# A change to a kernel

A Trainium2 kernel in raw Bass. Each change is traced through the code before it is run; then its result is given, and at the end why.

## The inputs

From the reference program:

~~~python
D_MODEL = 2048
BATCH = 1
SEQ = 256
DEPTH = 1
N_MIXERS = 3
GRID_W = 64
BRANCH_W = D_MODEL
NORM_EPS = 1e-6
POOL_WINDOWS = (2, 4, 8, 16)
N_POOL_GROUPS = 4
POOL_GROUP_DIM = BRANCH_W // N_POOL_GROUPS
GLA_HEADS = 4
GLA_KEY_W = D_MODEL // 2
GLA_VAL_W = BRANCH_W
GLA_DK = GLA_KEY_W // GLA_HEADS
GLA_DV = GLA_VAL_W // GLA_HEADS
GLA_LOWRANK = 16
GLA_TAU = 16.0
GLA_CHUNK = 64
ATTN_HEAD_DIM = 128
ATTN_HEADS = BRANCH_W // ATTN_HEAD_DIM
ATTN_KV_HEADS = 4
ATTN_GROUP = ATTN_HEADS // ATTN_KV_HEADS
ATTN_Q_W = ATTN_HEADS * ATTN_HEAD_DIM
ATTN_KV_W = ATTN_KV_HEADS * ATTN_HEAD_DIM
ATTN_BLOCK = 128
ROPE_AXIS_DIM = ATTN_HEAD_DIM // 2
ROPE_THETA = 10000.0
DEPTH_2 = 2
CHUNK = 64
N_MIXERS_2 = 2
EPS = 1e-6
A_HEADS = 16
A_HEAD_DIM = 128
A_INNER = A_HEADS * A_HEAD_DIM
CONV_K = 4
B_HEADS = 16
B_HEAD_DIM = 128
B_INNER = B_HEADS * B_HEAD_DIM
LEFT_CHUNKS = 8
BAND = (LEFT_CHUNKS + 1) * CHUNK
REL_CLIP = 256
_drawn_inputs = setup_inputs
def setup_inputs(seed=0):
    out = dict(first_inputs(seed))
    for name, value in second_inputs(seed + 1).items():
        if name != "x":
            out[name + "_2"] = value
    return out
def setup_inputs(seed=0):
    import zlib
    import numpy as np
    out = dict(_drawn_inputs(seed))
    spreads = {}
    factors = {'b_mod': 3.402,
     'norm_w_2': 3.201,
     'a_out_norm_w_2': 5.351,
     'b_q_norm_w_2': 8.0,
     'b_k_norm_w_2': 8.0}
    for name, (base, spread) in spreads.items():
        noise = np.random.default_rng([zlib.crc32(name.encode()), seed]).standard_normal(out[name].shape)
        drawn = base * np.exp(spread * noise) if base else spread * noise
        out[name] = __import__('jax').numpy.asarray(drawn.astype(out[name].dtype))
    for name, factor in factors.items():
        out[name] = (out[name] * factor).astype(out[name].dtype)
    return out
~~~

## The kernel

This version passes the check below. Parts that the changes do not touch are left out, as marked.

~~~python
from contextlib import ExitStack
import numpy as np
import concourse.bass as bass
from concourse import mybir
F32 = mybir.dt.float32
F32R = mybir.dt.float32r
ACT = mybir.ActivationFunctionType
ALU = mybir.AluOpType
P = 128
D = 2048
T = 256
KT = D // P
GC = 512
GM = GC // P
SLAB_K = 2
SLABS = KT // SLAB_K
RAW_SLOTS = 4
HL_SLOTS = 8
AHEAD = 15
EPS = 1e-6
HEADS = 16
CHUNK = 64
BATCH = 4
WINDOWS = (2, 4, 8, 16)
PAD = 8
REL = 2 * T + 1
MASKED = -3e38
MOD_SLOTS = 4
U_SLOTS = 8
REACH = T // 2 + PAD
PAIRS = BATCH * (T + P)
GATES = 2 * KT
G_GRP, G_WOUT, G_A, G_AOUT, G_B, G_BOUT, G_END = 0, 4, 8, 24, 28, 44, 48
# ... lines 34 to 40 stand in the diff
O_H = KT
O_Z = O_H + 4
O_A = O_Z + KT
O_AO = O_A + 4
O_B = O_AO + KT
T_A = O_Z
T_B = T_A + 4
V_BMOD, V_PSC, V_FG, V_NW0, V_NW1, V_CONV = 0, 48, 64, 80, 96, 112
V_ONW, V_QNW, V_KNW, V_ALOG, V_DTB, V_END = 304, 305, 306, 307, 323, 339
C_ID, C_GT, C_ONE, C_UP, C_BD, C_M1, C_M2, C_END = 0, 128, 256, 384, 640, 768, 896, 1024
class Num:
    def __init__(self, c, var=None, mul=0):
        self.c, self.var, self.mul = c, var, mul
    def __add__(self, k):
        return Num(self.c + k, self.var, self.mul)
    def times(self, k):
        return Num(self.c * k, self.var, self.mul * k)
    @property
    def v(self):
        return self.c if self.var is None or self.mul == 0 else self.var * self.mul + self.c
class Own:
    def __init__(self, main):
        self.main, self.count, self.steps, self.loop_of = main, {}, [], None
    def also(self, sem):
        self.count[sem.name] = self.count.get(sem.name, Num(0)) + 1
        return sem
    def up(self, sem):
        self.also(sem)
        self.steps.append((sem, self.count[sem.name]))
        return sem
    def last(self, k=1):
        sem, n = self.steps[-k]
        return sem, n.v
    def reset(self):
        self.steps = [(self.main, self.count[self.main.name])]
    def enter(self, i, per):
        for s, k in per.items():
            self.count[s.name] = Num(self.count.get(s.name, Num(0)).c, i, k)
        self.loop_of = (dict(self.count), per)
        self.reset()
    def leave(self, times):
        was, per = self.loop_of
        rose = {n: self.count[n].c - was.get(n, Num(0)).c for n in self.count}
        told = {s.name: k for s, k in per.items()}
        assert {n: k for n, k in rose.items() if k} == told, (rose, told)
        for n in self.count:
            self.count[n] = Num(was[n].c + was[n].mul * times)
        self.reset()
def slab_of(g):
    return g.times(SLABS) + (N_WOUT - G_WOUT * SLABS)
def scale_at(kt):
    return kt if kt < 5 else kt + 4 + (kt > 6)
# ... lines 93 to 99 stand in the diff
    return max(k for k in range(i) if MOD_SLOT[k] == MOD_SLOT[i])
def program(nc, weights, mod_w, x_t, c_d, vecs_d, consts_d, window_d, w_ab_d, bias_d, out_d):
    ctx = ExitStack()
    with ctx:
        top = [nc.sbuf_base + (-nc.sbuf_base) % 64]
        def at(name, shape, dtype, offset=None):
            size = int(np.prod(shape[1:])) * 4
            if offset is None:
                offset = top[0]
                top[0] += size + (-size) % 32
            return nc.alloc_sbuf_tensor_at(name, shape, dtype, offset=offset)
        def sem(name):
            return ctx.enter_context(nc.semaphore(name))
        raw = at("raw", [P, RAW_SLOTS, SLAB_K * GC], F32)
        w_hi_at = top[0]
        w_hi = at("w_hi", [P, HL_SLOTS, SLAB_K * GC], F32R)
        w_lo_at = top[0]
        w_lo = at("w_lo", [P, HL_SLOTS, SLAB_K * GC], F32R)
        a_at = top[0]
        a_hi = at("a_hi", [P, KT, T], F32R)
        a_lo = at("a_lo", [P, KT, T], F32R)
        b_at = top[0]
        b_hi = at("b_hi", [P, KT, T], F32R)
        b_lo = at("b_lo", [P, KT, T], F32R)
        vo_at = top[0]
        vo = at("vo", [P, KT, T], F32)
        x_at = top[0]
        xres = at("xres", [P, KT, T], F32)
        t0_at = top[0]
        t0 = at("t0", [P, 8 * REACH], F32)
        t1 = at("t1", [P, 4 * T], F32)
        t2 = at("t2", [P, 4 * T], F32)
        t34_at = top[0]
        t3 = at("t3", [P, 4 * T], F32)
        t4 = at("t4", [P, 4 * T], F32)
        vecs = at("vecs", [P, V_END], F32)
        consts = at("consts", [P, C_END], F32)
        roots = at("roots", [P, T + 2], F32)
        r1 = roots[:, 0:T]
        r2 = at("r2", [P, T], F32)
        ones_r = at("ones_r", [P, P], F32R)
        gains = at("gains", [P, KT], F32)
        gate_half = at("gate_half", [P, KT], F32)
        modv = at("modv", [P, 3 * KT], F32)
        small = at("small", [P, 4], F32)
        r_tok = at("r_tok", [P, 2], F32)
        decay = at("decay", [P, 2 * HEADS], F32)
        beta = at("beta", [P, 2 * HEADS], F32)
        ab_t = at("ab_t", [P, 5, 2 * HEADS], F32)
        beta_now = at("beta_now", [P, 2, BATCH], F32)
        row_max = at("row_max", [P, 2, BATCH], F32)
        row_sum = at("row_sum", [P, 2, BATCH], F32)
# ... lines 152 to 204 left out
        s_opnd = sem("s_opnd")
        s_tmp = sem("s_tmp")
        s_rnd = sem("s_rnd")
        s_mod = [sem(f"s_mod{i}") for i in range(MOD_SLOTS + 2)]
        s_mod_used = sem("s_mod_used")
# ... lines 210 to 218 left out
        s_pool = sem("s_pool")
# ... lines 220 to 250 left out
        s_em = sem("s_em")
        s_kk = sem("s_kk")
        s_qk = sem("s_qk")
        s_l = sem("s_l")
        s_a = sem("s_a")
        s_ld = [sem("s_ld0"), sem("s_ld1")]
        s_ad = [sem("s_ad0"), sem("s_ad1")]
        s_blk = sem("s_blk")
        s_inv = sem("s_inv")
        s_invd = sem("s_invd")
        s_gains = sem("s_gains")
        s_scaled = sem("s_scaled")
        s_taps = sem("s_taps")
        s_zr = sem("s_zr")
        s_res = sem("s_res")
        s_rt = sem("s_rt")
        s_rtok = sem("s_rtok")
        s_qs = sem("s_qs")
        s_zbr = sem("s_zbr")
        s_xd = sem("s_xd")
        s_xb = sem("s_xb")
        s_vt = sem("s_vt")
        s_lx = [sem("s_lx0"), sem("s_lx1")]
        s_ax = [sem("s_ax0"), sem("s_ax1")]
        s_cx = [sem("s_cx0"), sem("s_cx1")]
        s_dense = sem("s_dense")
        s_solve_pe = sem("s_solve_pe")
        s_solve_act = sem("s_solve_act")
        s_solve_dve = sem("s_solve_dve")
        s_on = sem("s_on")
        s_zs = sem("s_zs")
        s_ones = sem("s_ones")
        s_sqh = sem("s_sqh")
        s_sql = sem("s_sql")
        s_bx = sem("s_bx")
        s_biased = sem("s_biased")
        s_bias = sem("s_bias")
        s_bn = sem("s_bn")
        s_score = sem("s_score")
        s_max = sem("s_max")
        s_prob = sem("s_prob")
        s_pn = sem("s_pn")
        s_pt = sem("s_pt")
        s_ptc_act = sem("s_ptc_act")
        s_ptc_dve = sem("s_ptc_dve")
        s_vn = sem("s_vn")
        s_pv = sem("s_pv")
        s_zb = sem("s_zb")
        s_y = sem("s_y")
        block = ctx.enter_context(nc.Block())
        @block.sync
        def _(sp):
# ... lines 303 to 312 stand in the diff
            def u_piece(kt, half):
                slot = 2 * (kt % 4) + half
                if kt >= 4:
                    sp.wait_ge(s_u_used[half], kt - 3)
                row = (2 * kt + half) * P
                sp.dma_start(u_ring[:, slot], weights[row:row + P, :]).then_inc(s_u[slot], 16)
            def land(q, slot):
                sp.dma_start(raw[:, slot], weights[bass.ds((q + U_PIECES).times(P).v, P), :]
                             ).then_inc(s_raw[slot], 16)
            def piece(q):
                if q >= RAW_SLOTS:
                    sp.wait_ge(s_lo, q - RAW_SLOTS + 1)
                land(Num(q), q % RAW_SLOTS)
            for kt in range(KT):
                if kt != 5:
                    mod_block(scale_at(kt))
                if kt < 4:
                    sp.dma_start(xres[:, 4 * kt:4 * kt + 4], x_t[:, 4 * kt:4 * kt + 4]).then_inc(s_x[kt], 16)
                u_piece(kt, 0)
                if kt == 4:
                    for k in range(4):
                        mod_block(shift_at(k))
                    mod_block(scale_at(5))
                u_piece(kt, 1)
                if kt == 6:
# ... lines 338 to 350 stand in the diff
                with sp.Fori(a // 4, b // 4) as i:
                    for k in range(4):
                        sp.wait_ge(s_lo, Num(k - 3, i, 4).v)
                        land(Num(k, i, 4), k)
            middle = slab_of(Num(G_A + 9)).c + AHEAD + SLABS + 1
            slabs_between(56, middle)
            sp.wait_ge(s_inv, 1)
            for k, tile in enumerate((inv, inv_t)):
                for half in range(2):
                    for b in range(4):
                        at_ = (half * 4 + b) * HEADS
                        dst = inv_d[k][32 * b:32 * b + 32, half].rearrange("s h t -> h s t")
                        sp.dma_start(dst, tile[at_:at_ + HEADS]).then_inc(s_invd, 16)
                    m = middle + 2 * k + half
                    sp.wait_ge(s_lo, m - RAW_SLOTS + 1)
                    land(Num(m), m % RAW_SLOTS)
            slabs_between(middle + 4, N_SLABS)
            for j in range(4):
                sp.wait_ge(s_y, j + 1)
                sp.dma_start(out_d[:, 4 * j:4 * j + 4], vo[:, 4 * j:4 * j + 4]).then_inc(s_outs[j], 16)
            for j in range(4):
                sp.wait_ge(s_outs[j], 16)
        @block.gpsimd
        def _(pool):
            pool.memset(small[:, 0:1], EPS).then_inc(s_eps, 1)
            pool.memset(small[:, 1:2], -0.5 * float(np.log(P))).then_inc(s_eps, 1)
            pool.wait_ge(s_silu_c, 1)
            pool.dma_start(consts[:], consts_d).then_inc(s_con, 16)
            pool.wait_ge(s_stat, 1)
            pool.dma_start(window[:], window_d).then_inc(s_window, 16)
            def x_again(j):
                pool.dma_start(xres[:, 4 * j:4 * j + 4], x_t[:, 4 * j:4 * j + 4]).then_inc(s_x_again[j], 16)
            for k in range(GATES):
                slot = GATE_SLOT[k]
                if k < 4:
                    if k == 0:
                        pool.wait_ge(s_u_sum, 1)
                    pool.wait_ge(s_hu, 4 * k + 4)
                    pool.wait_ge(s_tmp, 4 * k + 4)
                else:
                    pool.wait_ge(s_gate, max(m for m in range(k) if GATE_SLOT[m] == slot) + 1)
                row = (U_PIECES + N_SLABS + k) * P
                pool.dma_start(gate_ring[:, slot], weights[row:row + P, :]).then_inc(s_gate_in[slot], 16)
                if k == 25:
                    x_again(0)
                    x_again(1)
            for j in (2, 3):
                pool.wait_ge(s_gate, GATES + j - 3)
                x_again(j)
            pool.wait_ge(s_opnd, O_Z)
            pool.dma_start(ab_raw[:], w_ab_d.rearrange("p k c -> p (k c)")).then_inc(s_ab, 16)
            up = consts[:, C_UP:C_UP + T]
            up_tile = up[:, 0:P].unsqueeze(1).to_broadcast([P, BATCH, P])
            pool.wait_ge(s_ab_dve, 6)
            for i in range(4):
# ... lines 406 to 413 left out
                if i == 0:
                    pool.wait_ge(s_opnd, O_A)
# ... lines 416 to 504 left out
        def _(pe):
# ... lines 506 to 522 left out
            def group(free, n0, par, slot0, hi, lo, kt0=0, slabs=SLABS, ready=None,
                      fillers=None, products=by_channel):
                if free is not None:
                    pe.wait_ge(s_free, free.v)
                for s in range(slabs):
                    slot = (slot0 + s) % HL_SLOTS
                    pe.wait_ge(s_lo, (n0 + (s + 1)).v)
                    for kk in range(SLAB_K):
                        kt = s * SLAB_K + kk
                        if ready and (kt == 0 or ready(kt) != ready(kt - 1)):
                            pe.wait_ge(s_opnd, ready(kt))
# ... lines 534 to 571 left out
            def pool_windows(j):
# ... lines 573 to 582 left out
                last.then_inc(s_pool, 1)
# ... lines 584 to 613 left out
            def g_half(part, j):
                if part == 0:
                    pe.wait_ge(s_pooled, j + 1)
                for s in range(HALF_SLABS):
# ... lines 618 to 620 left out
                    for kk in range(SLAB_K):
                        kt = part * KT // 2 + s * SLAB_K + kk
                        if j == 0:
                            pe.wait_ge(s_opnd, kt + 1)
# ... lines 625 to 631 left out
            for j in range(4):
                if j < 2:
                    pe.wait_ge(s_silu_g, j + 1)
                group(Num(G_GRP + j - 1) if j > 1 else None, Num(N_GRP + j * GRP_SLABS), j % 2, j * GRP_SLABS,
# ... lines 636 to 652 left out
            def pairs(lhs, rhs, done, also=None):
                for h in range(BATCH):
                    k = h * T
                    nc.tensor.matmul(misc[:, k:k + T], lhs(h, 0), rhs(h, 0, T), start=True, stop=also is None)
# ... lines 657 to 693 left out
            def decay_and_beta():
                pe.wait_ge(s_ab_lo, 1)
                pe.wait_ge(s_opnd, operand_b(KT - 1))
# ... lines 697 to 734 left out
            def solve(j, step):
# ... lines 736 to 741 left out
                elif step == 1:
# ... lines 743 to 746 left out
                elif step == 2:
# ... lines 748 to 754 left out
                elif step == 3:
                    pe.wait_ge(s_solve_act, 6 * j + 3)
                    done = eight(1, t3, t0)
                elif step == 4:
# ... lines 759 to 762 left out
                elif step == 5:
# ... lines 764 to 768 left out
                elif step == 6:
# ... lines 770 to 806 left out
            def turn(c, i, mul):
                return Num(c + 3 * mul) if i is None else Num(c, i, mul)
# ... lines 809 to 836 left out
            def key_value_gate(i):
                g = Num(G_B + 1, i, 4) if i is not None else Num(G_B + 13)
# ... lines 839 to 858 left out
            return t[:, k0:k0 + 4].rearrange("p k t -> p (k t)")
        def halves_of_pairs():
            return (1, 0, T), (0, BATCH * T, P)
        @block.scalar
        def _(act):
            own = Own(s_hi)
            def hi_parts(n, count):
                for k in range(count):
                    m = n + k
                    if m.var is None and m.c >= N_SLABS:
                        return
                    q = m
                    act.wait_ge(s_raw[q.c % RAW_SLOTS],
                                Num(16 * (q.c // RAW_SLOTS + 1), q.var, 16 * q.mul // RAW_SLOTS).v)
                    if m.var is not None or m.c >= HL_SLOTS:
                        act.wait_ge(s_used, (m + (1 - HL_SLOTS)).v)
                    nc.scalar.activation(w_hi[:, m.c % HL_SLOTS], raw[:, q.c % RAW_SLOTS],
                                                 ACT.Copy).then_inc(own.up(s_hi), 1)
            def round_tiles(out, src, ready, bias=None):
                act.wait_ge(s_tmp, ready)
                if bias is None:
                    ins = nc.scalar.activation(out, src, ACT.Copy)
                else:
                    ins = nc.scalar.activation(out, src, ACT.Identity, bias=bias)
                ins.then_inc(own.up(s_rnd), 1)
            def round_scaled(out, src, scale):
                nc.scalar.activation(out, src, ACT.Copy, scale=scale).then_inc(own.up(s_rnd), 1)
            def rsqrt(out, src, done, scale=1.0, power=0.0):
                nc.scalar.activation(out, src, ACT.Ln, bias=eps, scale=scale).then_inc(own.up(s_act), 1)
                act.wait_ge(*own.last())
                nc.scalar.activation(out, out, ACT.Exp, bias=power, scale=-0.5).then_inc(own.up(done), 1)
            def modulated(kt):
                act.wait_ge(s_mod_used, scale_at(kt) + 1)
                if kt % 4 == 0:
                    act.wait_ge(s_x[kt // 4], 16)
                nc.scalar.activation(vo[:, kt], xres[:, kt], ACT.Copy, scale=modv[:, KT + kt:KT + kt + 1]
                                     ).then_inc(own.up(s_hu), 1)
            def squares(j):
                act.wait_ge(s_x[j], 16)
                if j == 3:
                    act.wait_ge(s_dve, 2)
                nc.scalar.activation((t0, t1, t2, t1)[j][:, 0:4 * T], wide(xres, 4 * j), ACT.Square
                                     ).then_inc(own.up(s_sq), 1)
            def operand_a(kt):
                round_tiles(a_hi[:, kt], tiles(t2)[:, kt % 4], kt + 1, bias=modv[:, kt:kt + 1])
            def u_by_token(j):
                act.wait_ge(s_u_sum, j + 1)
                for half in range(2):
                    src = acc[:, j] if j < 2 else misc[:, (j - 2) * 2 * GC:(j - 1) * 2 * GC]
                    nc.scalar.activation(u_tok[:, j, half], src[:, half * GC:(half + 1) * GC], ACT.Copy,
                                         scale=roots[:, T + half:T + half + 1]
                                         ).then_inc(own.up(s_utok if half else s_act), 1)
# ... lines 911 to 917 stand in the diff
                act.wait_ge(s_used, 4 * HALF_SLABS + HALF_SLABS * (j + 1))
                src = acc[:, j] if j < 2 else misc[:, (j - 2) * 2 * GC:(j - 1) * 2 * GC]
                nc.scalar.activation(wide(vo, 4 * j), src, ACT.Silu).then_inc(own.up(s_silu_g), 1)
            act.wait_ge(s_c, 16)
            nc.scalar.activation(silu_b[:], c_all[:], ACT.Silu).then_inc(own.up(s_silu_c), 1)
            act.wait_ge(s_eps, 2)
            for kt in range(4):
                modulated(kt)
                squares(kt)
            modulated(4)
            act.wait_ge(s_stat, 1)
            rsqrt(roots[:], misc[:, 2 * GC:2 * GC + T + 2], s_root, scale=1.0 / D)
            modulated(5)
            operand_a(0)
            operand_a(1)
            modulated(6)
            operand_a(2)
            operand_a(3)
            operand_a(4)
            for kt in range(7, KT):
                modulated(kt)
            for kt in range(5, 8):
                operand_a(kt)
            hi_parts(Num(0), 2)
            u_by_token(0)
            hi_parts(Num(2), 1)
            u_by_token(1)
            hi_parts(Num(3), 1)
            u_by_token(2)
            pooled_hi(0)
            hi_parts(Num(4), 1)
            u_by_token(3)
            for j in range(1, 4):
                pooled_hi(j)
# ... lines 952 to 959 stand in the diff
            for j in range(4):
                round_tiles(wide(a_hi, 4 * j), t2[:, 0:4 * T], O_H + 1 + j)
                hi_parts(Num(N_GRP + 9 + 2 * j), 2)
            hi_parts(Num(N_WOUT + 9), 6)
            for j in range(4):
                if j == 2:
                    act.wait_ge(s_ab, 16)
                    nc.scalar.activation(ab_hi[:], ab_raw[:], ACT.Copy).then_inc(own.up(s_ab_hi), 1)
                act.wait_ge(s_x1, j + 1)
                if j == 0:
                    act.wait_ge(s_gains, 1)
                for m in range(GM):
                    round_scaled(b_hi[:, 4 * j + m], xres[:, 4 * j + m], gains[:, 4 * j + m:4 * j + m + 1])
                if j >= 2:
                    act.wait_ge(s_sums, 2 * j - 1)
                plain, weighed = (t3, t4) if j == 0 else (t0, t1)
                nc.scalar.activation(plain[:, 0:4 * T], wide(xres, 4 * j), ACT.Square).then_inc(own.up(s_sq), 1)
                for m in range(GM):
                    nc.scalar.activation(tiles(weighed)[:, m], xres[:, 4 * j + m], ACT.Square,
                                                 scale=vecs[:, V_FG + 4 * j + m:V_FG + 4 * j + m + 1]
                                                     ).then_inc(own.up(s_sq), 1)
                n = slab_of(Num(G_WOUT + j)) + AHEAD
                if j == 3:
                    hi_parts(n, 3)
                    act.wait_ge(s_stat, 2)
                    rsqrt(r1, misc[:, 0:T], s_root, scale=1.0 / D)
                    act.wait_ge(s_var2, 1)
                    rsqrt(r2[:], r2[:], s_root, scale=1.0 / D)
                hi_parts(n + 3 if j == 3 else n, 5 if j == 3 else SLABS)
            act.wait_ge(s_ab_dve, 4)
            nc.scalar.activation(ab_t[:, 2], ab_t[:, 1], ACT.Exp).then_inc(own.up(s_ab_act), 1)
            nc.scalar.activation(ab_t[:, 3].rearrange("p (a h) -> p a h", a=2),
                                         misc[:, 1536:1600].rearrange("p (a h) -> p a h", a=2)[:, :, HEADS:],
                                         ACT.Exp, scale=-1.0).then_inc(own.up(s_ab_act), 1)
            nc.scalar.activation(ab_t[:, 4, 0:HEADS], vecs[:, V_ALOG:V_ALOG + HEADS], ACT.Exp
                ).then_inc(own.up(s_ab_act), 1)
            act.wait_ge(*own.last(3))
            nc.scalar.activation(ab_t[:, 2], ab_t[:, 2], ACT.Ln, bias=1.0).then_inc(own.up(s_ab_act), 1)
            def first_tap(g, src, to):
                act.wait_ge(s_scaled, (g + (1 - G_A)).v)
                act.wait_ge(*own.last())
                for m in range(GM):
                    col = (g + (-G_A)).times(16) + (V_CONV + 4 * m + 3)
                    nc.scalar.activation(tiles(to)[:, m], src[:, m * T:(m + 1) * T], ACT.Copy,
                                                 scale=vecs[:, bass.ds(col.v, 1)]).then_inc(own.up(s_tap), 1)
            def norm_inputs(g):
                act.wait_ge(s_taps, (g + (1 - G_A)).v)
                nc.scalar.activation(t1[:, 0:4 * T], t0[:, 0:4 * T], ACT.Silu).then_inc(own.up(s_act), 1)
                act.wait_ge(*own.last())
                nc.scalar.activation(t2[:, 0:4 * T], t1[:, 0:4 * T], ACT.Square).then_inc(own.up(s_sq2), 1)
            with act.Fori(0, 4) as i:
                own.enter(i, {s_tap: 8, s_act: 4, s_sq2: 2, s_rinv: 2, s_e: 1, s_hi: 16})
                for k, power in ((0, log_q), (1, 0.0)):
# ... lines 1013 to 1015 left out
                    hi_parts(n, 2)
                    norm_inputs(g)
                    hi_parts(n + 2, 2)
                    act.wait_ge(s_nrm, Num(1 + k, i, 2).v)
                    rsqrt(t3[:], misc[:, 0:1024], s_rinv, power=power)
                    hi_parts(n + 4, 3)
# ... lines 1022 to 1024 left out
                    hi_parts(n + 7, 1)
                own.leave(4)
            def solve_copies(j, step):
# ... lines 1028 to 1038 left out
                elif step in out:
                    act.wait_ge(s_solve_pe, 8 * j + step + 1)
                    nc.scalar.activation(*out[step], ACT.Copy).then_inc(own.up(s_solve_act), 1)
            for g in range(G_A + 8, G_AOUT):
# ... lines 1043 to 1049 left out
                for k in range(8):
# ... lines 1051 to 1065 left out
                    hi_parts(n + k, 1)
# ... lines 1067 to 1069 left out
            for j in range(4):
# ... lines 1071 to 1079 left out
                if j == 3:
                    hi_parts(n, 3)
                    act.wait_ge(s_stat, 4)
                    rsqrt(r1, misc[:, 0:T], s_root, scale=1.0 / D)
                    hi_parts(n + 3, 3)
                    act.wait_ge(s_rt, 1)
                    nc.scalar.activation(r_tok[:], misc[:, 512:514], ACT.Copy).then_inc(own.up(s_rtok), 1)
                    hi_parts(n + 6, 2)
                else:
                    hi_parts(n, SLABS)
            with act.Fori(0, 4) as i:
                own.enter(i, {s_act: 10, s_sq2: 2, s_sqh: 2, s_rinv: 2, s_vn: 1, s_prob: 1, s_ptc_act: 1, s_zb: 1,
                              s_rnd: 1, s_hi: 32})
                for k, power in ((0, log_q), (1, 0.0)):
# ... lines 1094 to 1097 left out
                    else:
                        act.wait_ge(s_opnd, Num(O_B, i, 1).v)
# ... lines 1100 to 1103 left out
                    hi_parts(n, 4)
                    act.wait_ge(s_nrm, Num(13 + k, i, 2).v)
                    rsqrt(t3[:], misc[:, 0:1024], s_rinv, scale=1.0 / P, power=power)
                    hi_parts(n + 4, 4)
# ... lines 1108 to 1114 left out
                hi_parts(n, 2)
# ... lines 1116 to 1119 left out
                        last = (half, h) == (0, BATCH - 1)
                        nc.scalar.activation(p_t[:, at_:at_ + w], p_t[:, at_:at_ + w], ACT.Exp,
                                                     bias=row_max[:, half, h:h + 1],
                                                     accum_out=row_sum[:, half, h:h + 1]
                                                         ).then_inc(own.up(s_prob if last else s_act), 1)
                hi_parts(n + 2, 4)
                act.wait_ge(s_pt, Num(1, i, 1).v)
                nc.scalar.activation(p_tt[:, 0:BATCH * T], misc[:, 0:BATCH * T], ACT.Copy
                    ).then_inc(own.up(s_ptc_act), 1)
                hi_parts(n + 6, 2)
                g = g + 1
                act.wait_ge(s_zbr, Num(1, i, 1).v)
                nc.scalar.activation(t1[:, 0:4 * T], t1[:, 0:4 * T], ACT.Silu).then_inc(own.up(s_zb), 1)
                hi_parts(slab_of(g) + AHEAD, 2)
                act.wait_ge(s_tmp, Num(T_B + 1, i, 1).v)
                nc.scalar.activation(a_hi[:, bass.ds(i * 4, 4)].rearrange("p k t -> p (k t)"),
                                             t1[:, 0:4 * T], ACT.Copy).then_inc(own.up(s_rnd), 1)
                hi_parts(slab_of(g) + (AHEAD + 2), 6)
                own.leave(4)
            for j in range(4):
                hi_parts(slab_of(Num(G_BOUT + j)) + AHEAD, SLABS)
        @block.vector
        def _(dve):
            own = Own(s_lo)
            def summed(tile, weight, col, start, out, done):
                nc.vector.tensor_tensor_reduce(out=tile, in0=tile, in1=weight, scale=1.0, scalar=start,
                                               op0=ALU.mult, op1=ALU.add, accum_out=out
                                               ).then_inc(own.up(done), 1)
            def add_gate(k):
                kt = k // 2
                slot = GATE_SLOT[k]
                dve.wait_ge(s_gate_in[slot], 16 * (GATE_SLOT[:k].count(slot) + 1))
                half, whole = gate_half[:, kt:kt + 1], modv[:, 2 * KT + kt:2 * KT + kt + 1]
                base = vecs[:, V_BMOD + 2 * KT + kt:V_BMOD + 2 * KT + kt + 1]
                if k % 2:
                    dve.wait_ge(s_gate, k)
                summed(gate_ring[:, slot], silu_b[:, k % 2 * (D // 2):(k % 2 + 1) * (D // 2)], kt,
                       half if k % 2 else base, whole if k % 2 else half, s_gate)
            def lo_parts(n, count):
                for k in range(count):
                    m = n + k
                    if m.var is None and m.c >= N_SLABS:
                        return
                    q = m
                    slot = m.c % HL_SLOTS
                    if m.var is None and m.c < HL_SLOTS:
                        if m.c < HL_SLOTS - 2:
                            dve.wait_ge(s_u_used[m.c % 2], KT - 3 + m.c // 2)
                        else:
                            dve.wait_ge(s_u_sum, 2 if m.c % 2 == 0 else 4)
                    dve.wait_ge(s_hi, (m + 1).v)
                    nc.vector.tensor_tensor(w_lo[:, slot], raw[:, q.c % RAW_SLOTS],
# ... lines 1172 to 1179 stand in the diff
                    ins = nc.vector.tensor_tensor(out_lo, src, hi.bitcast(F32), ALU.subtract)
                else:
                    ins = nc.vector.scalar_tensor_tensor(out=out_lo, in0=src, scalar=bias, in1=hi.bitcast(F32),
                                                         op0=ALU.add, op1=ALU.subtract)
                ins.then_inc(own.up(s_opnd), 1)
            def lo_scaled(kt, scales, col, rounded):
                dve.wait_ge(s_rnd, rounded)
                nc.vector.scalar_tensor_tensor(out=b_lo[:, kt], in0=xres[:, kt], scalar=scales[:, col + kt:col + kt + 1],
                                               in1=b_hi[:, kt].bitcast(F32), op0=ALU.mult, op1=ALU.subtract
                                               ).then_inc(own.up(s_opnd), 1)
            def add(out, in0, in1, op=ALU.add, done=None):
                nc.vector.tensor_tensor(out, in0, in1, op).then_inc(own.up(done or s_dve), 1)
            def scaled(out, src, scalar, row, done=None):
                nc.vector.scalar_tensor_tensor(out=out, in0=src, scalar=scalar, in1=row,
                                                       op0=ALU.mult, op1=ALU.mult
                                                           ).then_inc(own.up(done or s_dve), 1)
            def mod_column(i, col):
                slot = MOD_SLOT[i]
                dve.wait_ge(s_mod[slot], 16 * (mod_use(i) + 1))
                tile = mod_ring[:, slot] if slot < MOD_SLOTS else mod_late[:, slot - MOD_SLOTS]
                summed(tile, silu_b[:], col, vecs[:, V_BMOD + col:V_BMOD + col + 1], modv[:, col:col + 1], s_mod_used)
            def scale_column(kt):
                mod_column(scale_at(kt), KT + kt)
            def shift_column(kt):
                mod_column(shift_at(kt), kt)
# ... lines 1205 to 1210 stand in the diff
                lo_tiles(a_lo[:, kt], tiles(t2)[:, kt % 4], a_hi[:, kt], kt + 1, bias=modv[:, kt:kt + 1])
            def pooled_lo(j):
                dve.wait_ge(s_pool_hi, j + 1)
                src = acc[:, j] if j < 2 else misc[:, (j - 2) * 2 * GC:(j - 1) * 2 * GC]
                nc.vector.tensor_tensor(wide(b_lo, 4 * j), src, wide(b_hi, 4 * j).bitcast(F32), ALU.subtract
                                        ).then_inc(own.up(s_pooled), 1)
            def add_squares(j):
                dve.wait_ge(s_sq, j + 1)
                if j > 1:
                    dve.wait_ge(*own.last())
                add(t0[:, 0:4 * T], t0[:, 0:4 * T], (t0, t1, t2, t1)[j][:, 0:4 * T], done=s_sums if j == 3 else None)
            dve.wait_ge(s_vec, 16)
            nc.vector.tensor_scalar(vecs[:, V_BMOD + KT:V_BMOD + 2 * KT], vecs[:, V_BMOD + KT:V_BMOD + 2 * KT], 1.0, None,
                                    ALU.add).then_inc(own.up(s_dve), 1)
            dve.wait_ge(s_silu_c, 1)
            dve.wait_ge(*own.last())
            for kt in range(3):
                scale_column(kt)
            add_squares(1)
            scale_column(3)
            add_squares(2)
            add_squares(3)
            scale_column(4)
            for kt in range(4):
                shift_column(kt)
            scale_column(5)
            normed(0)
            normed(1)
            scale_column(6)
            operand_a(0)
            operand_a(1)
            normed(2)
            normed(3)
            shift_column(4)
            operand_a(2)
            normed(4)
            scale_column(7)
            operand_a(3)
            scale_column(8)
            operand_a(4)
            for kt in range(9, KT):
                scale_column(kt)
            for kt in range(5, 8):
                shift_column(kt)
# ... lines 1255 to 1272 stand in the diff
                dve.wait_ge(*own.last())
                dve.wait_ge(s_silu_g, j + 1)
                dve.wait_ge(s_used, N_GRP + GRP_SLABS * (j + 1))
                for m in range(GM):
                    scaled(tiles(z)[:, m], acc[:, j % 2, m * T:(m + 1) * T],
                           vecs[:, V_PSC + 4 * j + m:V_PSC + 4 * j + m + 1], vo[:, 4 * j + m],
                           done=s_tmp if m == 3 else None)
                lo_tiles(wide(a_lo, 4 * j), z[:, 0:4 * T], wide(a_hi, 4 * j), O_H + 1 + j)
                dve.sem_inc(own.also(s_free), 1)
                lo_parts(Num(N_GRP + 9 + 2 * j), 2)
            lo_parts(Num(N_WOUT + 9), 6)
            for j in range(4):
                dve.wait_ge(s_used, slab_of(Num(G_WOUT + j + 1)).c)
                dve.wait_ge(*own.last())
                dve.wait_ge(s_gate, 8 * (j + 1))
                dve.wait_ge(s_x_again[j], 16)
                for m in range(GM):
                    kt = 4 * j + m
                    nc.vector.scalar_tensor_tensor(
                        out=xres[:, kt], in0=acc[:, j % 2, m * T:(m + 1) * T],
                        scalar=modv[:, 2 * KT + kt:2 * KT + kt + 1], in1=xres[:, kt],
                        op0=ALU.mult, op1=ALU.add).then_inc(own.up(s_x1 if m == 3 else s_dve), 1)
                dve.sem_inc(own.also(s_free), 1)
                for m in range(GM):
                    lo_scaled(4 * j + m, gains, 0, O_Z + 4 * j + m + 1)
                if j in (1, 2):
                    dve.wait_ge(s_sq, 4 + 5 * j + 1)
                    add(t3[:], t3[:], t0[:, 0:4 * T], done=s_sums)
                    dve.wait_ge(s_sq, 4 + 5 * j + 5)
                    add(t4[:], t4[:], t1[:, 0:4 * T], done=s_sums)
                n = slab_of(Num(G_WOUT + j)) + AHEAD
                if j == 3:
                    lo_parts(n, 3)
                    dve.wait_ge(s_root, 2)
                    dve.wait_ge(s_stat, 3)
                    add(r2[:], misc[:, 512:512 + T], r1, ALU.mult)
                    dve.wait_ge(*own.last())
                    add(r2[:], r2[:], r1, ALU.mult, done=s_var2)
                    dve.wait_ge(s_root, 3)
                    add(r2[:], r2[:], r1, ALU.mult)
                    dve.wait_ge(*own.last())
                if j == 2:
                    dve.wait_ge(s_ab_hi, 1)
                    nc.vector.tensor_tensor(ab_lo[:], ab_raw[:], ab_hi[:].bitcast(F32), ALU.subtract
                                            ).then_inc(own.up(s_ab_lo), 1)
                lo_parts(n + 3 if j == 3 else n, 5 if j == 3 else SLABS)
            dve.wait_ge(s_ab_mm, 1)
            add(ab_c[0:2 * HEADS], misc[0:2 * HEADS, 1536:1536 + T], r2[0:2 * HEADS], ALU.mult, done=s_ab_dve)
            dve.wait_ge(s_ab_mm, 2)
            ab = misc[:, 1536:1600].rearrange("p (a h) -> p a h", a=2)
            halves = [ab_t[:, k].rearrange("p (a h) -> p a h", a=2) for k in range(5)]
# ... lines 1324 to 1370 left out
            with dve.Fori(0, 4) as i:
                own.enter(i, {s_dve: 39, s_free: 2, s_scaled: 2, s_taps: 2, s_qkn: 2, s_l: 1, s_a: 1, s_lo: 16})
                for k, out in ((0, q_n), (1, k_n)):
# ... lines 1374 to 1376 left out
                    lo_parts(n, 5)
                    dve.wait_ge(s_rinv, Num(1 + k, i, 2).v)
                    add(out[:], t1[:, 0:4 * T], t3[:], ALU.mult, done=s_qkn)
                    lo_parts(n + 5, 1)
# ... lines 1381 to 1388 left out
                    lo_parts(n + 6, 1)
# ... lines 1390 to 1392 left out
                    lo_parts(n + 7, 1)
# ... lines 1394 to 1417 left out
            for g in range(G_A + 8, G_AOUT):
# ... lines 1419 to 1423 left out
                for k in range(8):
# ... lines 1425 to 1455 left out
                    lo_parts(n + k, 1)
            dve.wait_ge(s_xb, 16)
            for j in range(4):
# ... lines 1459 to 1471 left out
                lo_parts(slab_of(Num(G_AOUT + j)) + AHEAD, SLABS)
# ... lines 1473 to 1475 left out
            with dve.Fori(0, 4) as i:
                own.enter(i, {s_free: 4, s_qs: 2, s_zbr: 1, s_sql: 2, s_bn: 2, s_biased: 1, s_max: 1, s_pn: 1, s_ptc_dve: 1, s_tmp: 1,
                              s_opnd: 1, s_dve: 6, s_lo: 32})
                for k, (out, w) in enumerate(((t2, V_QNW), (t0, V_KNW))):
# ... lines 1480 to 1486 left out
                    lo_parts(n, 5)
                    dve.wait_ge(s_rinv, Num(13 + k, i, 2).v)
                    scaled(out[:, 0:4 * T], t0[:, 0:4 * T], vecs[:, w:w + 1], t3[:], done=s_bn)
                    lo_parts(n + 5, 2)
# ... lines 1491 to 1505 left out
                    lo_parts(n + 7, 1)
# ... lines 1507 to 1509 left out
                lo_parts(n, 3)
# ... lines 1511 to 1517 left out
                lo_parts(n + 3, 3)
# ... lines 1519 to 1521 left out
                lo_parts(n + 6, 2)
# ... lines 1523 to 1528 left out
                lo_parts(n, 2)
                dve.wait_ge(s_rnd, Num(O_B + 1, i, 1).v)
                nc.vector.tensor_tensor(
                    a_lo[:, bass.ds(i * 4, 4)].rearrange("p k t -> p (k t)"), t1[:, 0:4 * T],
                    a_hi[:, bass.ds(i * 4, 4)].rearrange("p k t -> p (k t)").bitcast(F32), ALU.subtract
                        ).then_inc(own.up(s_opnd), 1)
                lo_parts(n + 2, 6)
                own.leave(4)
            for j in range(4):
# ... lines 1538 to 1540 left out
                lo_parts(slab_of(Num(G_BOUT + j)) + AHEAD, SLABS)
# ... lines 1542 to 1548 left out
def build_stream(i):
# ... lines 1550 to 1553 left out
    gate = i["w_mod"][0][:, 2 * D:].T.reshape(KT, P, 2, D // 2).transpose(0, 2, 1, 3).reshape(GATES, P, D // 2)
# ... lines 1555 to 1564 left out
def build_mod(i):
    blocks = i["w_mod"][0][:, :2 * D].T.reshape(2, KT, P, D)
    order = sorted([(scale_at(k), 1, k) for k in range(KT)] + [(shift_at(k), 0, k) for k in range(KT)])
# ... lines 1568 to 1615 left out
~~~

## The check

Each version is built for the chip and then run in the instruction-level simulator with its race detector on. The run must end, and the outputs must be finite and agree with the reference within bounds. A version can fail by a data race, a semaphore race, a deadlock, NaN or inf, wrong values, a read of memory that it has not written, or a refusal by the build. The simulator fills memory that was never written with NaN and refuses most reads of bytes that still belong to an earlier tile. The race detector takes semaphore waits and drains, with what follows from them, as order. Queue order serves between TensorE's matmuls and transposes, except in the row-tile case below; on another engine it does not order a compute instruction's write after an earlier compute instruction's read, whatever the distance. It also counts as data races, when nothing orders them, two engines on one PSUM bank and 32-partition quadrant, reads included; two matmuls from different row tiles of one tiling mode into one bank and quadrant; and two Pool instructions in which different Q7 cores both read or both write the same 16 partitions, the cores being counted from each operand's start partition. A wait on an engine's compute instruction covers its earlier compute instructions. Most reads of SBUF or PSUM bytes last written under another tensor's name are refused, padding included.

## Change 1, to the kernel above

~~~diff
--- before.py
+++ after.py
@@ -34,7 +34,7 @@
 GRP_SLABS = GM // SLAB_K
 HALF_SLABS = SLABS // 2
 N_GRP = 4 * SLABS
-N_GATE = 12
+N_GATE = 14
 U_PIECES = 2 * KT
 N_WOUT = N_GRP + 4 * GRP_SLABS
 N_SLABS = N_WOUT + (G_END - G_WOUT) * SLABS
@@ -93,7 +93,7 @@
 def shift_at(kt):
     return 5 + kt if kt < 4 else 11 if kt == 4 else 16 + kt
 GATE_SLOT = [k % 4 for k in range(24)] + [2 + k % 2 for k in range(24, GATES)]
-MOD_SLOT = [i % 4 for i in range(24)] + [4 + i % 2 for i in range(8)]
+MOD_SLOT = [i % 4 for i in range(26)] + [4 + i % 2 for i in range(6)]
 def mod_use(i):
     return MOD_SLOT[:i].count(MOD_SLOT[i])
 def mod_before(i):
@@ -303,10 +303,10 @@
             sp.dma_start(c_all[:], c_d.to_broadcast([P, D])).then_inc(s_c, 16)
             sp.dma_start(vecs[:], vecs_d).then_inc(s_vec, 16)
             def mod_block(i):
-                if 4 <= i < 24 or i >= 26:
+                if 4 <= i < 26 or i >= 28:
                     sp.wait_ge(s_mod_used, mod_before(i) + 1)
-                elif i >= 24:
-                    sp.wait_ge(s_pool, 2 if i == 24 else 4)
+                elif i >= 26:
+                    sp.wait_ge(s_pool, 2 if i == 26 else 4)
                 slot = MOD_SLOT[i]
                 to = mod_ring[:, slot] if slot < MOD_SLOTS else mod_late[:, slot - MOD_SLOTS]
                 sp.dma_start(to, mod_w[i]).then_inc(s_mod[slot], 16)
@@ -338,13 +338,16 @@
                     mod_block(shift_at(4))
             for kt in range(5, 8):
                 mod_block(shift_at(kt))
+            for kt in (8, 9):
+                mod_block(shift_at(kt))
             for q in range(8):
                 piece(q)
-            for kt in range(8, KT):
+            for kt in range(10, KT):
                 mod_block(shift_at(kt))
-                if kt > 8:
-                    piece(kt - 1)
-            piece(15)
+                if kt > 10:
+                    piece(kt - 3)
+            for q in range(13, 16):
+                piece(q)
             for q in range(16, 56):
                 piece(q)
             def slabs_between(a, b):
@@ -911,7 +914,7 @@
             def pooled_hi(j):
                 act.wait_ge(s_pool, j + 1)
                 if j == 0:
-                    act.wait_ge(s_mod_used, shift_at(8))
+                    act.wait_ge(s_mod_used, shift_at(10))
                 src = acc[:, j] if j < 2 else misc[:, (j - 2) * 2 * GC:(j - 1) * 2 * GC]
                 nc.scalar.activation(wide(b_hi, 4 * j), src, ACT.Copy).then_inc(own.up(s_pool_hi), 1)
             def gate_g(j):
@@ -952,8 +955,9 @@
                 hi_parts(Num(4 + j), 1)
             for kt in range(8, KT):
                 operand_a(kt)
-                hi_parts(Num(kt), 1)
-            hi_parts(Num(16), 11)
+                if kt >= 10:
+                    hi_parts(Num(kt - 2), 1)
+            hi_parts(Num(14), 13)
             for j in range(4):
                 gate_g(j)
                 hi_parts(Num(27 + 4 * j), 4 if j < 3 else 2)
@@ -1172,8 +1176,8 @@
                                                     w_hi[:, slot].bitcast(F32), ALU.subtract
                                                         ).then_inc(own.up(s_lo), 1)
                     since = m.c - N_GATE
-                    if m.var is None and since >= 0 and since % 4 < 3 and since // 4 * 3 + since % 4 < GATES:
-                        add_gate(since // 4 * 3 + since % 4)
+                    if m.var is None and since >= 0 and since % 5 < 4 and since // 5 * 4 + since % 5 < GATES:
+                        add_gate(since // 5 * 4 + since % 5)
             def lo_tiles(out_lo, src, hi, rounded, bias=None):
                 dve.wait_ge(s_rnd, rounded)
                 if bias is None:
@@ -1205,6 +1209,8 @@
             def normed(kt):
                 if kt == 0:
                     dve.wait_ge(s_root, 1)
+                if kt >= 4:
+                    dve.wait_ge(s_opnd, kt - 3)
                 scaled(tiles(t2)[:, kt % 4], xres[:, kt], modv[:, KT + kt:KT + kt + 1], r1, s_tmp)
             def operand_a(kt):
                 dve.wait_ge(s_mod_used, shift_at(kt) + 1)
@@ -1255,18 +1261,24 @@
                 normed(kt)
             for kt in range(5, 8):
                 operand_a(kt)
+            shift_column(8)
+            normed(8)
+            shift_column(9)
+            normed(9)
             lo_parts(Num(0), 4)
             pooled_lo(0)
             lo_parts(Num(4), 1)
             for j in range(1, 4):
                 pooled_lo(j)
                 lo_parts(Num(4 + j), 1)
-            for kt in range(8, KT):
+            operand_a(8)
+            operand_a(9)
+            for kt in range(10, KT):
                 shift_column(kt)
                 normed(kt)
-                lo_parts(Num(kt), 1)
+                lo_parts(Num(kt - 2), 1)
                 operand_a(kt)
-            lo_parts(Num(16), N_GRP - 7)
+            lo_parts(Num(14), N_GRP - 5)
             add(gains[:], vecs[:, V_FG:V_FG + KT], vecs[:, V_NW0:V_NW0 + KT], ALU.mult, done=s_gains)
             for j in range(4):
                 z = t2
~~~

### Trace

1. The diff, in order.
- `N_GATE` goes from 12 to 14: the slab at which `add_gate` starts.
- `MOD_SLOT`: blocks 24 and 25 move from `mod_late` slots 4, 5 to `mod_ring` slots 0, 1. Blocks 26 to 31 alternate 4, 5.
- `mod_block`: the `s_mod_used` and `s_pool` thresholds shift by two blocks.
- Sync queue: blocks for kt 8, 9 come before slab pieces 0 to 7; pieces 8 to 15 are regrouped.
- `pooled_hi(0)`: waits for `s_mod_used` `shift_at(10)`.
- ScalarE: slabs 8 to 13 go into the kt loop, then 13 slabs from 14.
- `lo_parts`: four gates per five slabs, formerly three per four.
- `normed`: a new wait on `s_opnd`.
- VectorE: `shift_column` and `normed` of 8, 9 go before `lo_parts(Num(0), 4)`; their `operand_a` stays after the pooled parts.

2. Constants: KT=16, SLABS=8, GRP_SLABS=2, N_GRP=32, N_WOUT=40. `shift_at`: 8→24, 9→25, 10→26, 15→31. `scale_at`: 8→13, 15→20.

3. Slots. The list has 26+6=32 entries: 24→0, 25→1, 26→4, 27→5, 28→4, 31→5. `mod_before(24)`=20, so its DMA waits for `s_mod_used` 21; block 25 waits for 22. VectorE uses blocks in index order: scales 9 to 15 bring the count to 21 and shifts 5 to 7 to 24. Both waits are met without pooling. For the reader, `mod_use(24)` is 6 (0, 4, ..., 20), so it waits for `s_mod[0]` at 112. DMA 24 cannot raise `s_mod[0]` before block 20 is used, so no earlier wait can take its increments.

4. The late slots. Block 26 takes slot 4 after `s_pool` 2, and 27 takes slot 5 after 4, the slots and thresholds 24 and 25 had. Block 28 waits for used 27, 29 for 28, 30 for 29, 31 for 30. Each means the slot's previous block is consumed.

5. Who overwrites `mod_ring` slots 0, 1 next? Its allocation is left out, but `pooled_hi(0)` guards `b_hi` with a `s_mod_used` wait, which suggests the ring lies under the b buffers. The count 26 means blocks 0 to 25 are used, including the in-place product that `summed` writes. `pooled_lo` writes `b_lo` after `s_pool_hi`, which follows that ScalarE wait. Could that wait hang? VectorE issues columns 8 and 9 before `lo_parts(Num(0), 4)`, and SP issues their DMAs before piece 0. Neither depends on `s_pool_hi`.

6. Tile `t2`. `normed(8)` writes quarter 0, last read by `operand_a(4)` on both engines. The new wait asks `s_opnd` ≥ 5, which counts `operand_a(0)` to (4) on VectorE, all issued earlier. VectorE's lo part itself waited for `s_rnd` 5, so the ScalarE read is covered. `normed(9)` needs 6, `normed(10)` needs 7, `normed(15)` needs 12; `normed(4)` needs 1 and follows `operand_a(2)`. No self-deadlock.

7. Are the two quarters left intact through pooling? `u_by_token` writes `u_tok`, 4×2×512 values, 16 KiB if four bytes each. The thresholds 2 and 4 of `s_pool` suggest that `mod_late`, also 16 KiB, lies over it. In the passing order `normed(8)` wrote `t2` while DMA 26 could fill `mod_late`, with nothing ordering them, so those do not overlap. The window DMA follows only `s_stat` 1 and runs beside `normed(0..7)`, so it does not lie there either. The address lines themselves are left out; the printed evidence points to no overlap.

8. Scalars. `normed(8)` reads scale column 8, use 14; `operand_a(7)` already waited for 24. `normed(9)` needs 15, also covered. ScalarE's `operand_a(8)` waits for `s_tmp` 9, after `shift_column(8)` on VectorE, and a wait on an instruction covers earlier ones. VectorE's `operand_a(8)` waits for `s_mod_used` 25 explicitly; the Trainium skill's VectorE page says the DRAIN does not make same-engine read-after-write safe.

9. Slab sequences. SP: 0 to 7; then kt 11 to 15 give 8 to 12; then 13, 14, 15; then 16 on. ScalarE: 0 to 7, then kt 10 to 15 give 8 to 13, then 14 to 26, then 27. VectorE: 0 to 7, 8 to 13, then 14 to 40 (27 slabs), then 41 to 48, 49 to 54. All three are complete and in order, so the `s_raw`, `s_hi` and `s_lo` counts agree.

10. Deadlock in the kt loop. At kt=10 VectorE runs column 26, `normed(10)`, then slab 8. ScalarE needs `s_tmp` 9, 10, 11 before slab 8: all issued. Piece 8 follows DMA 27, whose `s_pool` 4 was already needed by `pooled_lo(3)`. At kt=12, piece 10 follows DMA 29, which waits for used 28, reached at kt=11. At kt=14, piece 12 follows DMA 31, waiting for used 30, reached at kt=13. At kt=15, piece 13 needs `s_lo` 10 only. ScalarE slab 13 waits for `s_used` 6; part 0 of `g_half` uses kt 0 to 7 and `s_pooled` 2, both available.

11. Before the loop: pieces 4 to 7 wait for `s_lo` 1 to 4, all from `lo_parts(Num(0), 4)`, whose hi parts precede `pooled_hi(0)` on ScalarE. No cycle. Slab 24 on ScalarE waits for `s_used` 17, part 1's first slab, needing `s_opnd` from 9; `operand_a` is by then issued through 15.

12. Gates. m=14 to 17 give k=0 to 3, m=18 none, m=19 gives 4; since=38, m=52 gives 31. Each k occurs once, in order. Gate DMAs 0 to 3 wait up to `s_tmp` 16 and `s_hu` 16; `normed(15)` is issued before m=14. Later ones wait only for `s_gate` of their slot. All 32 lie before `dve.wait_ge(s_gate, 8)`, since m reaches 54 first. `x_again(0)` follows the wait for `s_gate` 24 at k=25, beyond k=20 and 21, the last in slots 0 and 1. Odd k still waits for `s_gate` k.

13. `own.last()` after the lo parts names whichever instruction came last, which covers the queue before it. `s_tmp`, `s_rnd` and `s_opnd` totals remain 16 at the end of the loop, so `O_H`+1+j still fits.

14. No fault was found. The riskiest new access is DMA 24 and 25 into ring slots 0, 1 shortly before `pooled_hi(0)`; `act.wait_ge(s_mod_used, shift_at(10))` closes it. The second, `normed(8)` on `t2`, is closed by `dve.wait_ge(s_opnd, kt - 3)`. What remains is the unprinted layout. The forecast is a pass.

Verdict before the run: it passes the check (chance of passing: 90 in 100).

### Result

The version passed the check. It also gave the right result on a Trainium2 chip.

## Why change 1 passed

A near version failed with a data race:

~~~text
RaceCondition: Single-core race (core 0)
WRITE(t2_60) without proper synchronization with prior op READ(t2_60) which is DVE instruction #66, but this WRITE is only synchronized with DVE instructions through #65.
[cut]
~~~

From that version to this one:

~~~diff
--- before.py
+++ after.py
@@ -1210,4 +1210,6 @@
                 if kt == 0:
                     dve.wait_ge(s_root, 1)
+                if kt >= 4:
+                    dve.wait_ge(s_opnd, kt - 3)
                 scaled(tiles(t2)[:, kt % 4], xres[:, kt], modv[:, KT + kt:KT + kt + 1], r1, s_tmp)
             def operand_a(kt):
~~~

The rule, from the check: on VectorE, queue order does not order a write after an earlier read. `normed(kt)` overwrites quarter `kt % 4` of `t2`, which `operand_a(kt - 4)` reads.

The change issues `normed(9)` right after `operand_a(5)` to `(7)`, with only `shift_column(8)`, `normed(8)` and `shift_column(9)` between. Without the new wait, `operand_a(7)`'s wait for `s_rnd` 8 reaches, through ScalarE's wait for `s_tmp` 8, only `normed(7)`, which precedes `operand_a(5)`. `s_mod_used` 24 reaches only `shift_column(7)`. So `operand_a(5)`'s read of quarter 1 is uncovered.

The near version reports a `t2` write ordered through DVE #65 but not after read #66. The likely pair is `normed(9)` against `operand_a(5)`, with #65 as `normed(7)`; the message does not name them. `normed(8)` is already covered: `shift_column(7)` follows `operand_a(4)`.

In this version `dve.wait_ge(s_opnd, kt - 3)` waits for 6 at kt=9, the increment of `operand_a(5)`. In the kernel before the change, slabs came in between: piece 4 waits for `s_lo` 1, issued after `operand_a(7)`, and VectorE waits for `s_hi` 5 on that slab before `normed(9)`.

This version's chip result was right; the near version on a chip is not run.

The trace in hindsight. Step 6 decided it: it found the new wait and its values, 6 for `normed(9)` included, and spelled out for `normed(8)` which `operand_a` increments the wait counts. It did not single out `normed(9)` as the write that lacked other cover; `normed(4)` and `normed(8)` had it already. Steps 5 and 7 guess at buffer placement because the allocations are left out, and step 10 leans on the left-out caller of `g_half`. The pass settles for the simulator that the early `t2` quarters and the ring reuse do not collide there.

To carry over. When a change moves VectorE writes earlier into a reused buffer, check for each write which semaphore value covers the last VectorE read of that part, since intervening work that was moved away may have carried that order.
